# Final-norm tail rewritten: gain row loaded by DMA, last down-projection unit finished one token tile at a time, output scaling shared by two engines

A Trainium2 kernel in raw Bass, reviewed for correctness before it was run.

## The reference

~~~python
import jax, jax.numpy as jnp
from jax import lax
import numpy as np
D_MODEL = 2048
BATCH = 1
SEQ = 256
DEPTH = 2
HEAD_DIM = 128
N_HEADS = D_MODEL // HEAD_DIM
N_SB_HEADS = N_HEADS // 2
N_FOX_HEADS = N_HEADS - N_SB_HEADS
Q_BLOCK = 128
POOL_WINDOWS = (2, 4, 8, 16)
N_POOL_GROUPS = len(POOL_WINDOWS)
POOL_GROUP = D_MODEL // N_POOL_GROUPS
D_FF = ((int(8 * D_MODEL / 3) + 255) // 256) * 256
CONV_WIDTH = 3
N_MOD = 6
EPS = 1e-6
N_ATTN_LAYERS = (DEPTH + 1) // 2
N_POOL_LAYERS = DEPTH // 2
kernel_name = "stickbreak_fox_pool_convffn_adaln"
def rms_norm(x, gain):
    xf = x.astype(jnp.float32)
    y = xf * lax.rsqrt(jnp.mean(xf * xf, axis=-1, keepdims=True) + EPS)
    return (y * gain.astype(jnp.float32)).astype(x.dtype)
def modulate(h, shift, scale):
    return h * (1.0 + scale[:, None, :]) + shift[:, None, :]
def attention_mixer(h, w_in, b_forget, w_out):
    B, S, D = h.shape
    proj = h @ w_in
    qkv = proj[..., :3 * D].reshape(B, S, 3, N_HEADS, HEAD_DIM)
    q = qkv[:, :, 0].transpose(0, 2, 1, 3)
    k = qkv[:, :, 1].transpose(0, 2, 1, 3)
    v = qkv[:, :, 2].transpose(0, 2, 1, 3)
    f_logit = proj[..., 3 * D:].astype(jnp.float32) + b_forget.astype(jnp.float32)
    F = jnp.cumsum(jax.nn.log_sigmoid(f_logit), axis=1).transpose(0, 2, 1)
    nb = S // Q_BLOCK
    q_blocks = q.reshape(B, N_HEADS, nb, Q_BLOCK, HEAD_DIM).transpose(2, 0, 1, 3, 4)
    F_blocks = F.reshape(B, N_FOX_HEADS, nb, Q_BLOCK).transpose(2, 0, 1, 3)
    starts = jnp.arange(nb, dtype=jnp.int32) * Q_BLOCK
    s_idx = jnp.arange(S)
    v_sb, v_fx = v[:, :N_SB_HEADS], v[:, N_SB_HEADS:]
    scale = HEAD_DIM ** -0.5
    def block(args):
        qb, Fq, start = args
        t_idx = start + jnp.arange(Q_BLOCK)
        z = jnp.einsum('bhqd,bhkd->bhqk', qb, k).astype(jnp.float32) * scale
        z_sb, z_fx = z[:, :N_SB_HEADS], z[:, N_SB_HEADS:]
        strict = s_idx[None, :] < t_idx[:, None]
        log_rest = jnp.where(strict, jax.nn.log_sigmoid(-z_sb), 0.0)
        log_after = lax.cumsum(log_rest, axis=3, reverse=True) - log_rest
        w_sb = jnp.where(strict, jnp.exp(jax.nn.log_sigmoid(z_sb) + log_after), 0.0)
        o_sb = jnp.einsum('bhqk,bhkd->bhqd', w_sb.astype(v.dtype), v_sb)
        causal = s_idx[None, :] <= t_idx[:, None]
        logits = z_fx + Fq[..., :, None] - F[:, :, None, :]
        p = jax.nn.softmax(jnp.where(causal, logits, -jnp.inf), axis=-1)
        o_fx = jnp.einsum('bhqk,bhkd->bhqd', p.astype(v.dtype), v_fx)
        return jnp.concatenate([o_sb, o_fx], axis=1)
    out = lax.map(block, (q_blocks, F_blocks, starts))
    out = out.transpose(1, 0, 3, 2, 4).reshape(B, S, D)
    return out @ w_out
def pool_mixer(h, w_pool, pool_scale):
    B, S, D = h.shape
    hf = h.astype(jnp.float32).reshape(B, S, N_POOL_GROUPS, POOL_GROUP)
    cs = jnp.cumsum(hf, axis=1)
    pos = jnp.arange(S)
    diffs = []
    for g, w in enumerate(POOL_WINDOWS):
        c_g = cs[:, :, g]
        lagged = jnp.pad(c_g, ((0, 0), (w, 0), (0, 0)))[:, :S]
        count = jnp.minimum(pos + 1, w).astype(jnp.float32)[None, :, None]
        diffs.append((c_g - lagged) / count - hf[:, :, g])
    d = jnp.stack(diffs, axis=2).astype(h.dtype)
    y = jnp.einsum('bsgc,gce->bsge', d, w_pool).reshape(B, S, D)
    return y * pool_scale
def conv_ffn(h, w_up, conv_w, conv_b, w_down):
    S = h.shape[1]
    u = h @ w_up
    up = jnp.pad(u, ((0, 0), (CONV_WIDTH - 1, 0), (0, 0)))
    y = conv_b
    for i in range(CONV_WIDTH):
        y = y + up[:, i:i + S] * conv_w[i]
    a, g = jnp.split(y, 2, axis=-1)
    return (jax.nn.silu(g) * a) @ w_down
def setup_inputs(seed: int = 0) -> dict:
    key = jax.random.key(seed)
    ks = jax.random.split(key, 16)
    n = jax.random.normal
    D, F2 = D_MODEL, 2 * D_FF
    return {
        "x": n(ks[0], (BATCH, SEQ, D), jnp.float32),
        "c": n(ks[1], (BATCH, D), jnp.float32),
        "w_mod": n(ks[2], (DEPTH, D, N_MOD * D), jnp.float32) * (0.5 * D ** -0.5),
        "b_mod": n(ks[3], (DEPTH, N_MOD * D), jnp.float32) * 0.02,
        "norm_gain": 1.0 + 0.1 * n(ks[4], (DEPTH, 2, D), jnp.float32),
        "w_attn_in": n(ks[5], (N_ATTN_LAYERS, D, 3 * D + N_FOX_HEADS), jnp.float32) * D ** -0.5,
        "b_forget": jax.random.uniform(ks[6], (N_ATTN_LAYERS, N_FOX_HEADS), jnp.float32, 1.0, 4.0),
        "w_attn_out": n(ks[7], (N_ATTN_LAYERS, D, D), jnp.float32) * D ** -0.5,
        "w_pool": n(ks[8], (N_POOL_LAYERS, N_POOL_GROUPS, POOL_GROUP, POOL_GROUP), jnp.float32) * POOL_GROUP ** -0.5,
        "pool_scale": 1.0 + 0.1 * n(ks[9], (N_POOL_LAYERS, D), jnp.float32),
        "w_up": n(ks[10], (DEPTH, D, F2), jnp.float32) * D ** -0.5,
        "conv_w": n(ks[11], (DEPTH, CONV_WIDTH, F2), jnp.float32) * CONV_WIDTH ** -0.5,
        "conv_b": n(ks[12], (DEPTH, F2), jnp.float32) * 0.02,
        "w_down": n(ks[13], (DEPTH, D_FF, D), jnp.float32) * D_FF ** -0.5,
        "final_gain": 1.0 + 0.1 * n(ks[14], (D,), jnp.float32),
    }
def reference(x, c, w_mod, b_mod, norm_gain, w_attn_in, b_forget, w_attn_out, w_pool, pool_scale,
              w_up, conv_w, conv_b, w_down, final_gain):
    cond = jax.nn.silu(c)
    for l in range(DEPTH):
        mod = cond @ w_mod[l] + b_mod[l]
        sh1, sc1, g1, sh2, sc2, g2 = jnp.split(mod, N_MOD, axis=-1)
        h = modulate(rms_norm(x, norm_gain[l, 0]), sh1, sc1)
        i = l // 2
        if l % 2 == 0:
            y = attention_mixer(h, w_attn_in[i], b_forget[i], w_attn_out[i])
        else:
            y = pool_mixer(h, w_pool[i], pool_scale[i])
        x = x + g1[:, None, :] * y
        h = modulate(rms_norm(x, norm_gain[l, 1]), sh2, sc2)
        x = x + g2[:, None, :] * conv_ffn(h, w_up[l], conv_w[l], conv_b[l], w_down[l])
    return rms_norm(x, final_gain)
_drawn_inputs = setup_inputs
def setup_inputs(seed=0):
    import zlib
    import numpy as np
    out = dict(_drawn_inputs(seed))
    spreads = {}
    factors = {'conv_b': 7.199}
    for name, (base, spread) in spreads.items():
        noise = np.random.default_rng([zlib.crc32(name.encode()), seed]).standard_normal(out[name].shape)
        drawn = base * np.exp(spread * noise) if base else spread * noise
        out[name] = __import__('jax').numpy.asarray(drawn.astype(out[name].dtype))
    for name, factor in factors.items():
        out[name] = (out[name] * factor).astype(out[name].dtype)
    return out
~~~

## The kernel before

This version passed the check below.

Parts that the change does not touch are left out, as marked.

~~~python
from contextlib import ExitStack
import concourse.bass as bass
from concourse import mybir
ALU = mybir.AluOpType
ACT = mybir.ActivationFunctionType
F32 = mybir.dt.float32
F32R = mybir.dt.float32r
AX_X = mybir.AxisListType.X
P = 128
NEG = -1.0e30
EPS = 1e-6
ds = bass.ds
def decoder_trunk(nc, x, c, w_mod, b_mod, norm_gain, w_attn_in, b_forget, w_attn_out, w_pool,
                  pool_scale, w_up, conv_w, conv_b, w_down, final_gain, out):
    _, SEQ, D = x.shape
    LAYERS = w_mod.shape[0]
    F2 = w_up.shape[2]
    FF = F2 // 2
    NF = b_forget.shape[1]
    HD = 128
    QT = SEQ // P
    KT = D // P
    FT = FF // P
    FT2 = 2 * FT
    assert SEQ == 256 and D == 2048 and LAYERS == 2 and NF == 8 and FT == 44
    SCALE = float(HD) ** -0.5
    NH = D // HD
    NSB = NH - NF
    UNIT_K, UNIT_N = 4, 512
    Q_QKV, Q_OUT, Q_UP, Q_DOWN = 12, 4, 2 * FT // 4, FT // 4
    QUAD_OUT = Q_QKV
    QUAD_FFN = [Q_QKV + Q_OUT, Q_QKV + Q_OUT + Q_UP + Q_DOWN + 1]
    QUAD_POOL = QUAD_FFN[1] - 1
    QUADS = QUAD_FFN[1] + Q_UP + Q_DOWN
    UNITS = 4 * QUADS
    START = 24
    H0 = START
    BLOCKS = [(0, 4), (4, 4), (8, 3)]
    G_OUT = Q_QKV
    G_FFN = [G_OUT + 4, G_OUT + 4 + 2 * 11 + 12 + 4]
    G_POOL = G_FFN[1] - 4
    CHUNKS = w_mod.shape[2] // 512
    SH1, SC1, G1, SH2, SC2, G2 = [16 * n for n in range(6)]
    with ExitStack() as ctx:
        def sb(name, shape, dt=F32):
            return ctx.enter_context(nc.sbuf_tensor(name, shape, dt))
        def sem(name):
            return ctx.enter_context(nc.semaphore(name))
# ... lines 49 to 89 left out
        ps = ctx.enter_context(nc.psum_tensor("ps", [P, 8, 512], F32))
# ... lines 91 to 96 left out
        k1 = held1[:, 0:1024].rearrange("p (h t) -> p h t", h=4)
        q1 = held1[:, 1024:2048].rearrange("p (h t) -> p h t", h=4)
        v1 = held1[:, 2048:3072].rearrange("p (a n) -> p a n", a=QT)
        k3 = held0[:, 2048:3072].rearrange("p (h t) -> p h t", h=4)
        K_OF, Q_OF, V_OF = (kT, k1, kT, k3), (qT, q1, qT, qT), (vv, v1, vv, vv)
        att = work[:, 3072:3072 + 8 * 384].rearrange("p (b n) -> p b n", b=8)
        ya = work[:, 0:1024].rearrange("p (t n) -> p t n", t=4)
        yg = work[:, 1024:2048].rearrange("p (t n) -> p t n", t=4)
        zs = work[:, 0:2048].rearrange("p (b a n) -> p b a n", b=2, a=QT)
        xn = work[:, 0:2048].rearrange("p (s a n) -> p s a n", s=2, a=QT)
        tmpn = work[:, 2048:3072].rearrange("p (t n) -> p t n", t=4)
        junk = work[:, 2048:3072].rearrange("p (a n) -> p a n", a=QT)
        gated = work[:, 3072:4096].rearrange("p (a n) -> p a n", a=QT)
        grow_out = work[:, 0:2048]
        grow_mlp = work[:, 4096:6144]
        o_tok = raw[:, 0:2, :]
        CWcol = lambda l, i: (3 + 3 * l + i) * P
        CBcol = lambda l: (9 + l) * P
        GAIN, PSC, FGAIN = 16, 80, 96
        def mod_slot(c_all, j):
            if isinstance(c_all, int) and c_all < 2 and j >= 4:
                return early[:, 4 * c_all + j - 4]
            if extra(c_all, j):
                if j == 7:
                    return pmat[:, 0:3, :].rearrange("p g n -> p (g n)")[:, 0:1024].rearrange("p (k n) -> p k n", k=2)
                return work[:, 1024 * (j - 1):1024 * j].rearrange("p (k n) -> p k n", k=2)
            return mraw[:, j % 4]
        def extra(c_all, j):
            return isinstance(c_all, int) and 2 <= c_all < 8 and j >= 5
        def mod_landing(c_all, j):
            if isinstance(c_all, int) and c_all < 2:
# ... lines 128 to 136 left out
        def gate_bank(c_all):
            return 4 if c_all >= 44 else SUM_BANK[c_all]
        def bank_tile(g2, t):
            return ps[:, 2 * g2 + t // 2, (t % 2) * 256:(t % 2) * 256 + 256]
        def wide_bank(block, half):
            return (4 * (block % 2) + 4 * half) % 8
        def pool_bank(gr, a):
            return ps[:, 4 + 2 * (gr % 2) + a, :]
        ROWS = [112, 96, 96] + [FT2] * 8
        XD = [0, 0, 24, 32, 56]
        T_BANKS = {1: ((4, 5), (6, 7), (4, 5), (6, 7)), 2: ((4, 5), (6, 7), (4, 5), (6, 7)),
                   3: ((4, 5), (6, 7), (4, 5), (6, 7))}
        GATE_BANKS = (4, 5, 6, 7)
# ... lines 150 to 205 left out
        p_ready = sem("p_ready")
        att_free = sem("att_free")
        o_done = sem("o_done")
        o_hi = sem("o_hi")
        o_lo = sem("o_lo")
        conv_act = sem("conv_act")
        conv_tap = sem("conv_tap")
        low_out = sem("low_out")
        taps_done = sem("taps_done")
        silu_done = sem("silu_done")
        gg_ready = sem("gg_ready")
        ghi_ready = sem("ghi_ready")
        glo_ready = sem("glo_ready")
        pool_y = sem("pool_y")
        pool_res = sem("pool_res")
        y_ready = sem("y_ready")
        dve_step = sem("dve_step")
        s_out = sem("out_stored")
        SCHED = {}
        for hg in range(4):
            base = 24 + 8 * hg
            if hg == 0:
                a, b, o = [1, 1, 3, 4], [3, 4, 5, 6], [5, 6, 8, 9]
            elif hg < 3:
                a, b, o = [0, 1, 3, 4], [2, 3, 5, 6], [4, 5, 7, 8]
            else:
                a, b, o = [0, 0, 1, 1], [2, 2, 3, 3], [4, 4, 5, 5]
            for n in range(4):
                for kind, at in (("z", a[n]), ("c", b[n]), ("o", o[n])):
                    SCHED.setdefault(base + at, []).append((kind, 4 * hg + n))
        ORDER = {"z": 0, "c": 1, "o": 2}
        for v in SCHED.values():
            v.sort(key=lambda s: (ORDER[s[0]], s[1]))
        ALLOC = {}
# ... lines 240 to 259 left out
        def qkv_done(pos):
            return pos // 4 if START <= pos < 48 and pos % 4 == 3 else None
        def split_at(q, j):
            u = 4 * q + j
            if isinstance(u, int) and u < START:
# ... lines 265 to 273 left out
        OUT_UNITS = [(0, 0), (0, 1), (0, 2), (1, 0), (1, 1), (1, 2), (0, 3), (1, 3)] + \
# ... lines 275 to 278 left out
        CH_MLP = 20
        COST = {"z": (1.0, 0.65), "c": (0.55, 1.08), "o": (0.35, 0.65)}
        COST_F = {"z": (1.9, 1.55), "c": (0.45, 0.33), "o": (0.35, 0.65)}
        FREE = {}
# ... lines 283 to 288 left out
        MOD_AT = {pos: [] for pos in range(POS0, 64)}
# ... lines 290 to 300 left out
        G_LAST = CH_MLP - 3
        def column_of(ch):
            return ch if ch < 8 else ch + 4 if ch < CH_MLP - 4 else ch - 8
        ROW_AT = {}
        MOD_SUM = {}
# ... lines 306 to 314 left out
        SUM_INSIDE = (31, 38)
# ... lines 316 to 320 left out
        MODS = {pos: 8 + sum(1 for p in range(pos) if mod_sum_at(p) is not None) for pos in range(64)}
        DOWN = [(0, 0), (0, 1), (0, 2), (1, 0), (1, 1), (1, 2), (0, 3), (1, 3)] + \
               [(cg, ks) for cg in (2, 3) for ks in range(4)]
        DOWN_RES = {6: 0, 7: 1, 11: 2, 15: 3}
        LAST_DOWN = [(0, 0), (0, 1), (1, 0), (1, 1), (0, 2), (1, 2),
                     (2, 0), (2, 1), (2, 2), (3, 0), (3, 1), (3, 2)]
        LAST_RES = {4: 0, 5: 1, 8: 2, 11: 3}
        STEPS, SUM_STEPS = [], {}
# ... lines 329 to 341 left out
        WORK = ([0.0] + [1.28] * 15) * ((44 - CH_MLP) // 2)
        MLP_AT, MLP_SUM = {}, {}
# ... lines 344 to 358 left out
        SUM_BANK = {MLP_SUM[v]: SUM_STEPS[v] for v in MLP_SUM}
        PAIRS = (44 - CH_MLP) // 2
# ... lines 361 to 372 left out
        C_IDENT, C_ONES = 2, 3
        C_MASKS = C_ONES + 6 + 2 + 6
        C_POOL = C_MASKS + sum(1 + (2 << gr) - 1 + 4 + 2 for gr in range(4))
        block = ctx.enter_context(nc.Block())
        @block.sync
        def _(sp):
# ... lines 379 to 391 left out
            def load(q, j, src):
# ... lines 393 to 396 left out
                elif isinstance(q, int) and 4 * q + j < START + 4:
# ... lines 398 to 400 left out
                    if u % 6 >= 3:
                        sp.wait_ge(lo_ready, split_at(u // 4, u % 4)[0] + 2)
                    else:
                        sp.wait_ge(sub_used, 2 * u + 2)
                else:
                    sp.wait_ge(lo_ready, 8 * q + 2 * j - 6 - H0)
                sp.dma_start(raw[:, j % 4, :].rearrange("p (k n) -> p k n", k=UNIT_K),
                             src.rearrange("(k p) n -> p k n", p=P)).then_inc(raw_landed[j % 4], 16)
            for pos in range(48):
                if pos == 4:
                    with nc.allow_non_contiguous_dma("the eight forget columns, the bias on every partition"):
                        sp.dma_start(wf[:, :, :], w_attn_in[0, :, 3 * D:3 * D + NF]
                                     .rearrange("(k p) n -> p k n", p=P)).then_inc(s_wf, 16)
                        sp.dma_start(bfb[:, :], b_forget[0:1, :].to_broadcast([P, NF])).then_inc(s_wf, 16)
                hg, kind, ks = qkv_unit(pos)
                col = {"q": 0, "k": D, "v": 2 * D}[kind] + 512 * hg
                load(pos // 4, pos % 4, w_attn_in[0, 512 * ks:512 * ks + 512, col:col + 512])
            for n, (cg, ks) in enumerate(OUT_UNITS):
                if n == 6:
                    sp.wait_ge(z_done, NH)
                    sp.dma_start(grow_out[:, 512:2048], b_mod[0:1, 2 * D + 512:3 * D].to_broadcast([P, D - 512])).then_inc(gate_bias, 16)
                load(QUAD_OUT + n // 4, n % 4,
                     w_attn_out[0, 512 * ks:512 * ks + 512, 512 * cg:512 * cg + 512])
            for l in range(LAYERS):
# ... lines 425 to 428 left out
                def gate_bias_row():
                    sp.dma_start(grow_mlp, b_mod[l:l + 1, 5 * D:6 * D].to_broadcast([P, D])).then_inc(gate_bias, 16)
                if l == 0:
                    sp.wait_ge(o_lo, NH)
                    gate_bias_row()
                for g0, n in BLOCKS:
# ... lines 435 to 438 left out
                    if own:
                        sp.wait_ge(pool_res, 8)
                        gate_bias_row()
                    with sp.Fori(own, n) as i:
                        for half in range(2):
                            for ks in range(4):
                                load(q + 2 * i + half, ks,
                                     w_up[l, 512 * ks:512 * ks + 512, ds(half * FF + 512 * g0 + 512 * i, 512)])
                    q += 2 * n
                    if n == 4:
                        for u in range(16):
                            cg, ks = DOWN[u]
                            load(q + u // 4, u % 4,
                                 w_down[l, 512 * (g0 + ks):512 * (g0 + ks) + 512, 512 * cg:512 * cg + 512])
                        q += 4
                    else:
                        for u in range(12):
                            cg, ks = LAST_DOWN[u]
                            load(q + u // 4, u % 4,
                                 w_down[l, 512 * (g0 + ks):512 * (g0 + ks) + 512, 512 * cg:512 * cg + 512])
                        q += 3
            for b in range(8):
                k0, a = 4 * (b // 2), b % 2
                sp.wait_ge(y_ready, b + 1)
                sp.dma_start(out[0, a * P:(a + 1) * P, k0 * P:(k0 + 4) * P],
                             o_tok[:, a, k0 * P:(k0 + 4) * P]).then_inc(s_out, 16)
            sp.wait_ge(s_out, 16 * 8)
        @block.gpsimd
        def _(pool):
            steps = [0]
            def const(ins):
                ins.then_inc(consts, 1)
                steps[0] += 1
            def select(t, cmp, fill, base, cm, step):
                pool.wait_ge(consts, steps[0])
                const(pool.affine_select(out=t, in_=t, compare_op=cmp, fill=fill, base=base,
                                         pattern=[[step, t.shape[-1]]], channel_multiplier=cm))
            def land(l, c_l, j, slot, landed):
                pool.dma_start(slot, w_mod[l, 256 * j:256 * j + 256, ds(512 * c_l, 512)]
                               .rearrange("(k p) n -> p k n", p=P)).then_inc(landed, 16)
            def early_piece(c_all, c_l, j):
# ... lines 480 to 595 left out
        def _(pe):
            mm = nc.tensor.matmul
            def sub(q, j, h, k, last_half, first, act_hi, act_lo, g2):
                low, s0 = split_at(q, j)
                pe.wait_ge(lo_ready, low + h + 1)
                s = (s0 + h) % 4
                for kk in range(2):
# ... lines 603 to 610 left out
                i.then_inc(sub_used, 1)
            def unit(q, j, k0, first, last, act_hi, act_lo, g2, h_need=None, sum_of=None):
                for h in range(2):
                    if h_need is not None:
                        pe.wait_ge(hlo_ready, h_need + k0 + 2 * h + 2)
                    if h and sum_of is not None:
                        mod_sum(*sum_of)
                    sub(q, j, h, k0 + 2 * h, last and h == 1, first and h == 0, act_hi, act_lo, g2)
            def unit_wide(q, j, k0, first, last, bank, h_need):
                for half in range(2):
                    pe.wait_ge(hlo_ready, h_need + k0 + 2 * half + 2)
                    low_at, s0 = split_at(q, j)
                    pe.wait_ge(lo_ready, low_at + half + 1)
                    s = (s0 + half) % 4
                    for wide in ((True, False), (False, True))[half]:
# ... lines 626 to 636 left out
                    i.then_inc(sub_used, 1)
            def unit_tok(q, j, k0, first, last, act_hi, act_lo, g2, h_need=None):
                for h in range(2):
                    if h_need is not None:
                        pe.wait_ge(hlo_ready, h_need + k0 + 2 * h + 2)
                    low, s0 = split_at(q, j)
                    pe.wait_ge(lo_ready, low + h + 1)
                    s = (s0 + h) % 4
                    for kk in range(2):
                        k = k0 + 2 * h + kk
                        for a in range(QT):
                            o = ps[:, 2 * g2 + a, :]
                            ah, al = (w[:, k, a * P:(a + 1) * P] for w in (act_hi, act_lo))
                            st = first and h == 0 and kk == 0
                            sp_ = last and h == 1 and kk == 1
                            mm(o, ah, w_hi[:, s, kk, :], start=st, stop=False)
                            mm(o, ah, w_lo[:, s, kk, :], start=False, stop=False)
                            i = mm(o, al, w_hi[:, s, kk, :], start=False, stop=sp_)
                    i.then_inc(sub_used, 1)
            def unit_raw(pos):
                hg, kind, ks = qkv_unit(pos)
                slot, j = "kqv".index(kind), pos % 4
                pe.wait_ge(raw_landed[j], 16 * (pos // 4 + 1))
                for kk in range(UNIT_K):
                    k = 4 * ks + kk
                    pe.wait_ge(t_ready, k + 1)
                    st, sp_ = part_first(pos) and kk == 0, part_last(pos) and kk == 3
                    w = raw[:, j, UNIT_N * kk:UNIT_N * kk + UNIT_N]
                    if kind == "v":
                        for a in range(QT):
                            i = mm(ps[:, 2 * slot + a, :], xnT[:, k, a * P:(a + 1) * P], w, start=st, stop=sp_)
                    else:
                        for t in range(4):
                            i = mm(bank_tile(slot, t), w[:, t * P:(t + 1) * P], xnT[:, k, :],
                                   start=st and t % 2 == 0, stop=sp_, skip_group_check=True)
                    if kk % 2:
                        i.then_inc(sub_used, 1)
            def group_slot_free(g):
                pe.wait_ge(bank0_free, g - 1)
                pe.wait_ge(bank1_free, g - 1)
            def mod_sum(c_all, a, o_written):
                pe.wait_ge(mod_added, c_all + 1)
# ... lines 679 to 703 left out
            def out_gate_sum(ch):
                pe.wait_ge(mod_added, ch + 1)
                pe.wait_ge(mod_ready, ch)
                mm(ps[:, row_bank(ch), :], ones[:, :], macc[:, (ch + 1) % 2, 0, :],
                   start=True, stop=True).then_inc(mod_red, 1)
            def gate_rows(col, banks=GATE_BANKS):
                for cg, bank in enumerate(banks):
                    for t in range(4):
                        i = mm(ps[:, bank, t * P:(t + 1) * P], col(4 * cg + t).to_broadcast([P, P]), ident[:, :],
                               start=True, stop=True)
                    i.then_inc(gate_fill, 1)
            def transposes(n, c):
                pe.wait_ge(xn_dve, 4 * n + c - 3)
# ... lines 717 to 905 left out
            def mlp(l):
                q, g, nm, step = QUAD_FFN[l], G_FFN[l], 2 * l + 1, 0
                for block, (g0, n) in enumerate(BLOCKS):
# ... lines 909 to 933 left out
                    g += 2 * n
                    slot = wide_bank(block, 0) // 2
                    order = DOWN if n == 4 else LAST_DOWN
                    if l == 0:
                        sums_read(step)
                    for u, (cg, ks) in enumerate(order):
                        if ks == 0:
                            group_slot_free(g + cg)
                        if l == 0 and step in MLP_SUM:
                            group_slot_free(g + 1)
                            chunk_sum(step)
                        elif l == 1 and block == 0 and u == 2:
                            group_slot_free(g + 1)
                            gate_sum(47, 0)
                        pe.wait_ge(glo_ready, 2 * (11 * l + g0 + ks + 1))
                        unit_tok(q + u // 4, u % 4, 4 * ks, ks == 0, ks == n - 1, g_hi, g_lo, slot + cg % 2)
                        step += 1
                    q += 4
                    g += 4
            mlp(0)
            pe.wait_ge(gps_ready, 1)
            pe.wait_ge(t_ready, 2 * KT)
            pe.wait_ge(mod_ready, 44)
            gate_rows(lambda k: gps[:, k:k + 1])
            group_slot_free(G_POOL + 1)
            transposes(2, 0)
            transposes(2, 1)
            def pool_project(gr):
                group_slot_free(G_POOL + gr)
                unit_tok(QUAD_POOL, gr, 4 * gr, True, True, h_hi, h_lo, gr % 2, h_need=2 * KT)
            def pool_tokens(gr):
                pe.wait_ge(bank0_free, G_POOL + gr + 1)
                pe.wait_ge(bank1_free, G_POOL + gr + 1)
                pe.wait_ge(t_ready, 2 * KT + 12 + 4 * (gr % 2))
                if gr >= 2:
# ... lines 969 to 971 left out
                mm(pool_bank(gr, 1), pmat[:, gr, P:2 * P], z0, start=True, stop=False)
                mm(pool_bank(gr, 1), pmat[:, gr, 2 * P:3 * P], z1, start=False, stop=True).then_inc(pool_y, 1)
            pe.wait_ge(consts, C_POOL)
            pool_project(0)
            transposes(2, 2)
            pool_project(1)
            transposes(2, 3)
            pool_tokens(0)
            pool_project(2)
            pool_tokens(1)
            pool_project(3)
            pool_tokens(2)
            pool_tokens(3)
            group_slot_free(G_POOL + 5)
            transposes(3, 0)
            transposes(3, 1)
            mlp(1)
            pe.wait_ge(gate_ready, 5)
            gate_rows(lambda k: prm[:, FGAIN + k:FGAIN + k + 1])
        @block.scalar
        def _(act):
            def A(o, i, f, **kw):
                return nc.scalar.activation(o, i, f, **kw)
            def split(q, j):
                act.wait_ge(raw_landed[j % 4], 16 * (q + j // 4 + 1))
                for h in range(2):
                    if slots_used(q, j, h) is not None:
                        act.wait_ge(sub_used, slots_used(q, j, h))
                    A(w_hi[:, (split_at(q, j)[1] + h) % 4, :, :],
                      raw[:, j % 4, h * 1024:(h + 1) * 1024].rearrange("p (k n) -> p k n", k=2),
                      ACT.Copy).then_inc(hi_ready, 1)
            def first_products(c_all, a, red):
                act.wait_ge(*mod_landing(c_all, 0))
                if red is not None:
                    act.wait_ge(mod_red, red)
                for kk in range(2):
                    A(macc[:, a, kk, :], mraw[:, 0, kk, :], ACT.Copy,
                      scale=cond[:, kk:kk + 1]).then_inc(mod_first, 1)
            def pair_start(i):
                act.wait_ge(*pair_landing(i, 0))
                act.wait_ge(mod_red, max(CH_MLP + 2 * i - 2, CH_MLP - 1))
                A(pair_whole(i), pair_slot(0), ACT.Copy, scale=cond[:, 0:1]).then_inc(pair_first, 1)
            def squares(n, cg):
                for a in range(QT):
                    if n == 0:
                        act.wait_ge(s_x, 16)
                    else:
                        act.wait_ge(x_done, XD[n] + 2 * cg + a + 1)
                        act.wait_ge(sq_ready, 8 * n + 2 * cg + a - 1)
                    A(raw[:, 2 + a, 512 * cg:512 * cg + 512] if n == 0 else junk[:, a, :],
                      x_tok[:, a, 512 * cg:512 * cg + 512], ACT.Square,
                      accum_out=ssq[:, n, a, cg:cg + 1]).then_inc(sq_ready, 1)
            def root(n):
                act.wait_ge(ms_ready, n + 1)
                A(nrm[:, n, 2, :], nrm[:, n, 1, :], ACT.Sqrt).then_inc(rt_ready, 1)
            def sqrt_table():
                A(scrap[:, :], ones[:, 0:1], ACT.Sqrt)
            def out_gate_copy():
                act.wait_ge(gate_fill, 1)
                act.wait_ge(z_done, NH)
                A(grow_out[:, 0:512], ps[:, 5, :], ACT.Copy).then_inc(gate_ready, 1)
            def gate_copy(cg):
                act.wait_ge(gate_fill, cg + 2)
                A(grow_mlp[:, 512 * cg:512 * cg + 512], ps[:, GATE_BANKS[cg], :], ACT.Copy).then_inc(gate_ready, 1)
            def normalized(n, c):
                if c >= 2:
                    act.wait_ge(x_t, 8 * n + 2 * c - 2)
                A(xn[:, c % 2, 1, :], x_tok[:, 1, 512 * c:512 * c + 512], ACT.Copy,
                  scale=nrm[:, n, 3, 1:2]).then_inc(xn_act, 1)
            def modulate(n, tiles=range(KT)):
                for t in tiles:
                    act.wait_ge(t_ready, n * KT + t + 1)
                    A(h_hi[:, t, :], tmpn[:, t % 4, :] if n else xnT[:, t, :], ACT.Copy).then_inc(hhi_ready, 1)
            act.wait_ge(c_t, 1)
            A(cond[:, :], ps[:, 7, 0:KT], ACT.Silu).then_inc(cond_s, 1)
# ... lines 1047 to 1279 left out
                            sqrt_table()
                        if last_block and u < 11 and u in LAST_RES:
                            squares(2 * l + 2, LAST_RES[u])
                        step += 1
                    q += 4
                    g += 2 * n + 4
            boundary(1, None, (16, 1), (16, 2))
            mlp(0)
            boundary(2, 1, (QUAD_POOL, 1), None)
            pool_evict(2)
            pool_evict(3)
            for cg in range(3):
                squares(3, cg)
            boundary(3, None, (QUAD_FFN[1], 1), (QUAD_FFN[1], 2))
            mlp(1)
            squares(4, 3)
            root(4)
        @block.vector
        def _(dve):
            V = nc.vector
            steps = [0]
            def step(ins):
                ins.then_inc(dve_step, 1)
                steps[0] += 1
                dve.wait_ge(dve_step, steps[0])
            def split(q, j, halves=(0, 1)):
                for h in halves:
                    high, s0 = split_at(q, j)
                    dve.wait_ge(hi_ready, high + h + 1)
                    if slots_used(q, j, h) is not None:
                        dve.wait_ge(sub_used, slots_used(q, j, h))
                    s = (s0 + h) % 4
                    V.tensor_tensor(w_lo[:, s, :, :],
                                    raw[:, j % 4, h * 1024:(h + 1) * 1024].rearrange("p (k n) -> p k n", k=2),
                                    w_hi[:, s, :, :].bitcast(F32), ALU.subtract).then_inc(lo_ready, 1)
            def piece(c_all, j, a):
                if j:
                    dve.wait_ge(*mod_landing(c_all, j))
                    for kk in range(2):
# ... lines 1319 to 1323 left out
                        V.scalar_tensor_tensor(macc[:, a, kk, :], mod_slot(c_all, j)[:, kk, :], cond[:, k:k + 1],
                                               macc[:, a, kk, :], ALU.mult, ALU.add).then_inc(mod_acc, 1)
                if j == 7:
                    dve.wait_ge(mod_acc, 14 * since(c_all) + 14)
                    V.tensor_tensor(macc[:, a, 0, :], macc[:, a, 0, :], macc[:, a, 1, :],
                                    ALU.add).then_inc(mod_added, 1)
            def pair_step(i, p):
                if p:
# ... lines 1332 to 1336 left out
                    V.scalar_tensor_tensor(pair_whole(i), pair_slot(p), cond[:, p:p + 1], pair_whole(i),
                                           ALU.mult, ALU.add).then_inc(pair_acc, 1)
            def mod_bias(c_all, l, c_l):
                dve.wait_ge(mod_red, c_all + 1)
                V.tensor_tensor(mods[:, ds(4 * c_l + 96 * l, 4)], ps[:, 7, 256:260],
                                prm[:, ds(P * (1 + l) + 4 * c_l, 4)], ALU.add).then_inc(mod_ready, 1)
            def gate_row(c_all):
                cg = c_all % 4
                dve.wait_ge(mod_red, c_all + 1)
                dve.wait_ge(gate_bias, 32 if c_all < 24 else 48)
                V.tensor_tensor(grow_mlp[:, 512 * cg:512 * cg + 512], ps[:, gate_bank(c_all), :],
                                grow_mlp[:, 512 * cg:512 * cg + 512], ALU.add).then_inc(mod_ready, 1)
            def out_gate_row(ch):
                cg = ch - G_LAST + 1
# ... lines 1351 to 1556 left out
            def gate_product(p):
                for b in range(2):
                    dve.wait_ge(silu_done, 2 * p + b + 1)
                    V.tensor_tensor(yg[:, 2 * b:2 * b + 2, :], yg[:, 2 * b:2 * b + 2, :],
                                    ya[:, 2 * b:2 * b + 2, :], ALU.mult).then_inc(gg_ready, 1)
            def gated_lo(p, i):
                for b in range(2):
                    dve.wait_ge(ghi_ready, 2 * p + b + 1)
                    V.tensor_tensor(g_lo[:, 4 * i + 2 * b:4 * i + 2 * b + 2, :], yg[:, 2 * b:2 * b + 2, :],
                                    g_hi[:, 4 * i + 2 * b:4 * i + 2 * b + 2, :].bitcast(F32),
                                    ALU.subtract).then_inc(glo_ready, 1)
            def low_add(groups, bank):
                for b in range(2):
                    dve.wait_ge(low_out, 2 * groups + b + 1)
                    V.tensor_tensor(low[:, 2 * b:2 * b + 2, :], ps[:, bank + 2 * b:bank + 2 * b + 2, 0:SEQ],
                                    low[:, 2 * b:2 * b + 2, :], ALU.add).then_inc((bank0_free, bank1_free)[b], 1)
            def earlier_taps(l, dst, first_tile, c0, g):
                for b in range(2):
                    dve.wait_ge((bank0_free, bank1_free)[b], g + 1)
                    dve.wait_ge(conv_act, c0 + 2 * b + 2)
                    for tap, sh in ((1, 1), (0, 2)):
# ... lines 1578 to 1585 left out
                    i.then_inc(taps_done, 1)
            def chunk_pieces(step):
                for i, p in MLP_AT[step]:
                    pair_step(i, p)
            def chunk_row(step):
                c = MLP_SUM.get(step - 1)
                if c is not None and c < 24:
                    gate_row(c)
            def chunk_bias(step):
                c = MLP_SUM.get(step - 1)
                if c is not None and c >= 24:
                    dve.wait_ge(col_ready, c - 23)
                    at = P * (1 + c // CHUNKS) + 4 * (c % CHUNKS)
                    V.tensor_tensor(mods[:, 96 + 4 * (c - 24):96 + 4 * (c - 24) + 4], colsum[:, c % 2, :],
                                    prm[:, at:at + 4], ALU.add).then_inc(mod_ready, 1)
            def mlp(l):
                q, g, step = QUAD_FFN[l], G_FFN[l], 0
                gates, before = (mod_ready, 24 * (l + 1)), 32 * l + 8
                for block, (g0, n) in enumerate(BLOCKS):
                    def pair_end(i, j):
                        p = g0 + i
                        if j == 0:
                            earlier_taps(l, yg, 4 * p + FT, 8 * (11 * l + p) + 4, g + 2 * i + 1)
                        elif j == 1:
                            dve.wait_ge(taps_done, 4 * (11 * l + p) + 2)
                            gate_product(11 * l + p)
                        elif j == 2:
                            gated_lo(11 * l + p, i)
                    for i in range(n):
                        p = g0 + i
                        for j in range(8):
# ... lines 1617 to 1642 left out
                    for u in range(12 if last_block else 16):
# ... lines 1644 to 1646 left out
                        if l == 0 and last_block and u == 8:
                            dve.wait_ge(mod_ready, 24 + 12)
                            V.tensor_tensor(gps[:, :], mods[:, 96 + G1:96 + G1 + KT], prm[:, PSC:PSC + KT],
                                            ALU.mult).then_inc(gps_ready, 1)
                            norm_gain_vec(2)
                        if not last_block or (u < 11 if l == 0 else 4 * q + u + 2 < UNITS):
                            split(q + (u + 2) // 4, (u + 2) % 4)
                        if l == 0:
                            chunk_bias(step)
                        if u < 3:
                            pair_end(n - 1, u)
                        if l == 1 and block == 0 and u == 2:
                            gate_row(47)
                        if block == 0 and u == 3:
                            dve.wait_ge(mod_ready, 24 * (l + 1))
                        cg = (LAST_RES if last_block else DOWN_RES).get(u)
                        if cg is not None:
                            residual(g + 2 * n + cg, 8 * q + 2 * u + 2, slot + cg % 2, grow_mlp, 512 * cg, gates,
                                     before + 2 * cg)
                        step += 1
                    before += 8
                    q += 4
                    g += 2 * n + 4
            def boundary(n, second, third):
                norm_stats(n)
                norm_rstd(n)
                normalized(n, 0)
                normalized(n, 1)
                modulate(n, range(0, 4))
                normalized(n, 2)
                normalized(n, 3)
                split(*second)
# ... lines 1679 to 1687 left out
            def pool_evict(u):
# ... lines 1689 to 1693 left out
                else:
                    dve.wait_ge(x_t, 2 * 8 + 2 * u + 6)
                V.tensor_copy(zs[:, u % 2, 1, :], ps[:, 2 * (u % 2) + 1, :]).then_inc(bank1_free, 1)
            boundary(1, (16, 1), (16, 2))
            dve.sem_inc(gg_ready, 1)
            mlp(0)
            boundary(2, (QUAD_POOL, 1), None)
            def pool_residual(gr):
                dve.wait_ge(pool_y, gr + 1)
                dve.wait_ge(gate_ready, 5)
                dve.wait_ge(x_done, 32 + 2 * gr)
                for a in range(QT):
                    V.tensor_tensor(gated[:, a, :], pool_bank(gr, a), grow_mlp[:, 512 * gr:512 * gr + 512],
                                    ALU.mult).then_inc(pool_res, 1)
                for a in range(QT):
                    dve.wait_ge(pool_res, 2 * gr + a + 1)
                    V.tensor_tensor(x_tok[:, a, 512 * gr:512 * gr + 512], x_tok[:, a, 512 * gr:512 * gr + 512],
                                    gated[:, a, :], ALU.add).then_inc(x_done, 1)
            norm_gain_vec(3)
            pool_residual(0)
            pool_evict(2)
            pool_residual(1)
            pool_evict(3)
            pool_residual(2)
            pool_residual(3)
            boundary(3, (QUAD_FFN[1], 1), (QUAD_FFN[1], 2))
            mlp(1)
            norm_stats(4)
            norm_rstd(4)
            for b in range(8):
                cg, a = b // 2, b % 2
                if a == 0:
                    dve.wait_ge(gate_fill, 5 + cg + 1)
                V.scalar_tensor_tensor(o_tok[:, a, 512 * cg:512 * cg + 512], x_tok[:, a, 512 * cg:512 * cg + 512],
                                       nrm[:, 4, 3, a:a + 1], ps[:, 4 + cg, :], ALU.mult, ALU.mult).then_inc(y_ready, 1)
_INS = ["x", "c", "w_mod", "b_mod", "norm_gain", "w_attn_in", "b_forget", "w_attn_out", "w_pool",
        "pool_scale", "w_up", "conv_w", "conv_b", "w_down", "final_gain"]
def kernel(**inputs):
    import numpy as np
    import concourse.bacc as bacc
    from concourse import mybir as mb
    from concourse.bass_utils import run_bass_kernel_spmd
    nc = bacc.Bacc("TRN2", target_bir_lowering=False, num_devices=1, dynamic_dma_scratch_size=8192)
    arrays, args = {}, []
    for name in _INS:
        a = np.ascontiguousarray(inputs[name])
        arrays[f"in_{name}"] = a
        args.append(nc.dram_tensor(f"in_{name}", a.shape, mb.dt.from_np(a.dtype), kind="ExternalInput").ap())
    shape = tuple(inputs["x"].shape)
    args.append(nc.dram_tensor("out_0", shape, mb.dt.from_np(np.dtype("float32")), kind="ExternalOutput").ap())
# ... lines 1744 to 1747 left out
~~~

## The change

The change shortens the end of the kernel, from the last down-projection unit to the output stores. The final gain now arrives as a broadcast DMA row in `work[:, 0:2048]` instead of going through PE and PSUM, so three quarters of the output can be multiplied by it before the statistics exist. The last unit runs token tile 0 to completion before tile 1 and signals each through `tail_done`. The residual, square and root of tile 0 can then overlap the matmuls of tile 1, with the scaling split between ScalarE and VectorE.

~~~diff
--- before.py
+++ after.py
@@ -108,8 +108,9 @@
         junk = work[:, 2048:3072].rearrange("p (a n) -> p a n", a=QT)
         gated = work[:, 3072:4096].rearrange("p (a n) -> p a n", a=QT)
         grow_out = work[:, 0:2048]
         grow_mlp = work[:, 4096:6144]
+        gain_row = work[:, 0:2048]
         o_tok = raw[:, 0:2, :]
         CWcol = lambda l, i: (3 + 3 * l + i) * P
         CBcol = lambda l: (9 + l) * P
         GAIN, PSC, FGAIN = 16, 80, 96
@@ -217,9 +218,16 @@
         ghi_ready = sem("ghi_ready")
         glo_ready = sem("glo_ready")
         pool_y = sem("pool_y")
         pool_res = sem("pool_res")
-        y_ready = sem("y_ready")
+        y_act = sem("y_act")
+        y_dve = sem("y_dve")
+        s_gain = sem("s_gain")
+        tail_done = sem("tail_done")
+        tail_ms = sem("tail_ms")
+        tail_rt = sem("tail_rt")
+        tail_rn = sem("tail_rn")
+        y_pre = sem("y_pre")
         dve_step = sem("dve_step")
         s_out = sem("out_stored")
         SCHED = {}
         for hg in range(4):
@@ -456,13 +464,15 @@
                             cg, ks = LAST_DOWN[u]
                             load(q + u // 4, u % 4,
                                  w_down[l, 512 * (g0 + ks):512 * (g0 + ks) + 512, 512 * cg:512 * cg + 512])
                         q += 3
+            sp.wait_ge(glo_ready, 2 * 11 * LAYERS)
+            sp.dma_start(gain_row, final_gain.rearrange("(o n) -> o n", o=1).to_broadcast([P, D])).then_inc(s_gain, 16)
             for b in range(8):
-                k0, a = 4 * (b // 2), b % 2
-                sp.wait_ge(y_ready, b + 1)
-                sp.dma_start(out[0, a * P:(a + 1) * P, k0 * P:(k0 + 4) * P],
-                             o_tok[:, a, k0 * P:(k0 + 4) * P]).then_inc(s_out, 16)
+                a, cg = b // 4, b % 4
+                sp.wait_ge(y_dve if cg % 2 else y_act, b // 2 + 1)
+                sp.dma_start(out[0, a * P:(a + 1) * P, 512 * cg:512 * cg + 512],
+                             o_tok[:, a, 512 * cg:512 * cg + 512]).then_inc(s_out, 16)
             sp.wait_ge(s_out, 16 * 8)
         @block.gpsimd
         def _(pool):
             steps = [0]
@@ -652,8 +662,22 @@
                             mm(o, ah, w_hi[:, s, kk, :], start=st, stop=False)
                             mm(o, ah, w_lo[:, s, kk, :], start=False, stop=False)
                             i = mm(o, al, w_hi[:, s, kk, :], start=False, stop=sp_)
                     i.then_inc(sub_used, 1)
+            def unit_by_tokens(q, j, k0, g2):
+                low, s0 = split_at(q, j)
+                for a in range(QT):
+                    for h in range(2):
+                        if a == 0:
+                            pe.wait_ge(lo_ready, low + h + 1)
+                        for kk in range(2):
+                            k, s = k0 + 2 * h + kk, (s0 + h) % 4
+                            o = ps[:, 2 * g2 + a, :]
+                            ah, al = (w[:, k, a * P:(a + 1) * P] for w in (g_hi, g_lo))
+                            mm(o, ah, w_hi[:, s, kk, :], start=False, stop=False)
+                            mm(o, ah, w_lo[:, s, kk, :], start=False, stop=False)
+                            i = mm(o, al, w_hi[:, s, kk, :], start=False, stop=h == 1 and kk == 1)
+                    i.then_inc(tail_done, 1)
             def unit_raw(pos):
                 hg, kind, ks = qkv_unit(pos)
                 slot, j = "kqv".index(kind), pos % 4
                 pe.wait_ge(raw_landed[j], 16 * (pos // 4 + 1))
@@ -945,9 +969,12 @@
                         elif l == 1 and block == 0 and u == 2:
                             group_slot_free(g + 1)
                             gate_sum(47, 0)
                         pe.wait_ge(glo_ready, 2 * (11 * l + g0 + ks + 1))
-                        unit_tok(q + u // 4, u % 4, 4 * ks, ks == 0, ks == n - 1, g_hi, g_lo, slot + cg % 2)
+                        if l == 1 and block and u == len(order) - 1:
+                            unit_by_tokens(q + u // 4, u % 4, 4 * ks, slot + cg % 2)
+                        else:
+                            unit_tok(q + u // 4, u % 4, 4 * ks, ks == 0, ks == n - 1, g_hi, g_lo, slot + cg % 2)
                         step += 1
                     q += 4
                     g += 4
             mlp(0)
@@ -985,10 +1012,8 @@
             group_slot_free(G_POOL + 5)
             transposes(3, 0)
             transposes(3, 1)
             mlp(1)
-            pe.wait_ge(gate_ready, 5)
-            gate_rows(lambda k: prm[:, FGAIN + k:FGAIN + k + 1])
         @block.scalar
         def _(act):
             def A(o, i, f, **kw):
                 return nc.scalar.activation(o, i, f, **kw)
@@ -1291,10 +1316,28 @@
             for cg in range(3):
                 squares(3, cg)
             boundary(3, None, (QUAD_FFN[1], 1), (QUAD_FFN[1], 2))
             mlp(1)
-            squares(4, 3)
-            root(4)
+            def last_square(a):
+                act.wait_ge(x_done, XD[4] + 6 + a + 1)
+                act.wait_ge(sq_ready, 8 * 4 + 6 + a - 1)
+                A(junk[:, a, :], x_tok[:, a, 1536:2048], ACT.Square, accum_out=ssq[:, 4, a, 3:4]).then_inc(sq_ready, 1)
+            def last_root(a):
+                act.wait_ge(tail_ms, a + 1)
+                A(nrm[:, 4, 2, a:a + 1], nrm[:, 4, 1, a:a + 1], ACT.Sqrt).then_inc(tail_rt, 1)
+            def scaled_out(a, cg):
+                act.wait_ge(tail_rn, a + 1)
+                act.wait_ge(y_pre, 2 * cg + a + 1)
+                A(o_tok[:, a, 512 * cg:512 * cg + 512], o_tok[:, a, 512 * cg:512 * cg + 512], ACT.Copy,
+                  scale=nrm[:, 4, 3, a:a + 1]).then_inc(y_act, 1)
+            last_square(0)
+            last_root(0)
+            scaled_out(0, 0)
+            last_square(1)
+            scaled_out(0, 2)
+            last_root(1)
+            scaled_out(1, 0)
+            scaled_out(1, 2)
         @block.vector
         def _(dve):
             V = nc.vector
             steps = [0]
@@ -1597,8 +1640,9 @@
                     dve.wait_ge(col_ready, c - 23)
                     at = P * (1 + c // CHUNKS) + 4 * (c % CHUNKS)
                     V.tensor_tensor(mods[:, 96 + 4 * (c - 24):96 + 4 * (c - 24) + 4], colsum[:, c % 2, :],
                                     prm[:, at:at + 4], ALU.add).then_inc(mod_ready, 1)
+            tail_at = {}
             def mlp(l):
                 q, g, step = QUAD_FFN[l], G_FFN[l], 0
                 gates, before = (mod_ready, 24 * (l + 1)), 32 * l + 8
                 for block, (g0, n) in enumerate(BLOCKS):
@@ -1659,9 +1703,11 @@
                             gate_row(47)
                         if block == 0 and u == 3:
                             dve.wait_ge(mod_ready, 24 * (l + 1))
                         cg = (LAST_RES if last_block else DOWN_RES).get(u)
-                        if cg is not None:
+                        if l == 1 and last_block and u == 11:
+                            tail_at.update(slot=slot + 1, g=g + 2 * n + 3)
+                        elif cg is not None:
                             residual(g + 2 * n + cg, 8 * q + 2 * u + 2, slot + cg % 2, grow_mlp, 512 * cg, gates,
                                      before + 2 * cg)
                         step += 1
                     before += 8
@@ -1717,16 +1763,53 @@
             pool_residual(2)
             pool_residual(3)
             boundary(3, (QUAD_FFN[1], 1), (QUAD_FFN[1], 2))
             mlp(1)
-            norm_stats(4)
-            norm_rstd(4)
-            for b in range(8):
-                cg, a = b // 2, b % 2
-                if a == 0:
-                    dve.wait_ge(gate_fill, 5 + cg + 1)
-                V.scalar_tensor_tensor(o_tok[:, a, 512 * cg:512 * cg + 512], x_tok[:, a, 512 * cg:512 * cg + 512],
-                                       nrm[:, 4, 3, a:a + 1], ps[:, 4 + cg, :], ALU.mult, ALU.mult).then_inc(y_ready, 1)
+            def gained(cg):
+                for a in range(QT):
+                    dve.wait_ge(x_done, XD[4] + 2 * cg + a + 1)
+                    V.tensor_tensor(o_tok[:, a, 512 * cg:512 * cg + 512], x_tok[:, a, 512 * cg:512 * cg + 512],
+                                    gain_row[:, 512 * cg:512 * cg + 512], ALU.mult).then_inc(y_pre, 1)
+            def last_gate(a):
+                dve.wait_ge(tail_done, a + 1)
+                V.tensor_tensor(gated[:, a, :], ps[:, 2 * tail_at["slot"] + a, :], grow_mlp[:, 1536:2048],
+                                ALU.mult).then_inc((bank0_free, bank1_free)[a], 1)
+            def last_add(a):
+                dve.wait_ge((bank0_free, bank1_free)[a], tail_at["g"] + 1)
+                V.tensor_tensor(x_tok[:, a, 1536:2048], x_tok[:, a, 1536:2048], gated[:, a, :],
+                                ALU.add).then_inc(x_done, 1)
+            def last_stats(a):
+                dve.wait_ge(sq_ready, 8 * 4 + 7 + a)
+                step(V.reduce_sum(nrm[:, 4, 0, a:a + 1], ssq[:, 4, a:a + 1, :], AX_X))
+                V.tensor_scalar(nrm[:, 4, 1, a:a + 1], nrm[:, 4, 0, a:a + 1], 1.0 / D, EPS,
+                                ALU.mult, ALU.add).then_inc(tail_ms, 1)
+            def last_rstd(a):
+                dve.wait_ge(tail_rt, a + 1)
+                V.reciprocal(nrm[:, 4, 3, a:a + 1], nrm[:, 4, 2, a:a + 1]).then_inc(tail_rn, 1)
+            def scaled_out(a):
+                dve.wait_ge(tail_rn, a + 1)
+                V.tensor_scalar(o_tok[:, a, 512:1024], o_tok[:, a, 512:1024], nrm[:, 4, 3, a:a + 1], None,
+                                ALU.mult).then_inc(y_dve, 1)
+            def last_out(a):
+                dve.wait_ge(x_done, XD[4] + 7 + a)
+                V.scalar_tensor_tensor(o_tok[:, a, 1536:2048], x_tok[:, a, 1536:2048], nrm[:, 4, 3, a:a + 1],
+                                       gain_row[:, 1536:2048], ALU.mult, ALU.mult).then_inc(y_dve, 1)
+            dve.wait_ge(s_gain, 16)
+            for cg in range(3):
+                gained(cg)
+            last_gate(0)
+            last_add(0)
+            last_stats(0)
+            last_gate(1)
+            last_rstd(0)
+            last_add(1)
+            dve.wait_ge(y_pre, 6)
+            scaled_out(0)
+            last_stats(1)
+            last_out(0)
+            last_rstd(1)
+            scaled_out(1)
+            last_out(1)
 _INS = ["x", "c", "w_mod", "b_mod", "norm_gain", "w_attn_in", "b_forget", "w_attn_out", "w_pool",
         "pool_scale", "w_up", "conv_w", "conv_b", "w_down", "final_gain"]
 def kernel(**inputs):
     import numpy as np
~~~

## The check

The check is the build for the chip, then a run in the instruction-level simulator with its race detector on. The run must end, and the outputs must be finite and agree with the reference within bounds. The ways it can end:

A. it passes
B. a data race: two accesses to the same memory (SBUF, PSUM or DRAM) that nothing orders, a PSUM bank conflict among them
C. a semaphore race: a wait that different increments can meet, or an increment or clear that is not ordered with a wait and can change what the wait sees
D. deadlock or hang: instructions wait on each other for ever, whether the build finds the cycle, the simulator stops, or the run times out
E. NaN or inf turns up in an output or on the way
F. wrong values: finite, but they differ from the reference by more than the check allows
G. a read of memory that was never written or still holds another tile's data, or an access out of bounds
H. the build refuses the kernel: no space, an operand or instruction that the hardware rules do not allow, or a check of the builder such as low-precision accumulation
I. the chip stops the program with an error

## The review, before the run

**Checked and found safe**

- `gain_row` lies over `ya` and `yg`. SP waits `glo_ready` for 44 = 2·11·2, which is the last `gated_lo`. That follows ACT's read of `yg` (`ghi_ready`) and the product that reads `ya`. VectorE waits `s_gain` before it reads the row.
- `o_tok` is `raw` slots 0 and 1, last loaded for units 8 and 9. VectorE's split waited `hi_ready` for both and read them itself, and VectorE's later waits on its own `bank0_free` and `bank1_free` increments in the residual of column group 2 cover those reads before `gained` writes.
- `gated` is reused in `last_gate`. `gained(2)` has already waited `x_done` up to 56+4+2 = 62, so the adds of column group 2 are done.
- Bank indices agree: block 2 has `slot` 0, so `tail_at` gives slot 1, banks 2 and 3. `tail_at["g"]+1` matches the total of frees.
- `sq_ready` reaches 39 and 40 for `last_stats(0)` and `last_stats(1)`. `tail_ms`, `tail_rt` and `tail_rn` each get one increment per tile, in order.
- `y_act` is produced as (0,0), (0,2), (1,0), (1,2). `y_dve` is produced as (0,1), (0,3), (1,1), (1,3). SP's `b // 2 + 1` matches both.
- `scaled_out` on either engine waits for `y_pre` and `tail_rn`. `last_out` waits `x_done` 63+a.

**Least trusted: where `unit_by_tokens` is chosen**

PE uses `if l == 1 and block and u == len(order) - 1`. `BLOCKS` has three entries, so `block` is true for 1 and for 2. The new unit therefore runs twice in layer 1: block 1 at u=15 (`DOWN`, 16 units) and block 2 at u=11 (`LAST_DOWN`, 12 units). VectorE's matching test is `l == 1 and last_block and u == 11`, which fires once.

*Effect on `sub_used`.* The block 1 call gives two increments to `tail_done` and none to `sub_used`. Let N0 be the count expected at the end of block 1. VectorE's ordinary residual there waits for N0, but `sub_used` stands at N0−2.

PE can still go on. Unit 0 of block 2 was split at u=14, its banks 0–3 are free, and `group_slot_free` needs only column group 2's release. That unit raises `sub_used` to N0, and the residual passes one unit late.

Every later `sub_used` wait is met one unit late too. The split of unit u+2 then needs unit u+1 finished instead of unit u. In the visible code this slows the pipeline without closing a cycle. The last requirement, the split of u=11, is met by u=10. Some ACT and VectorE code is left out, so a hang is possible but not shown.

*Effect on `tail_done`.* After block 1 the semaphore is already 2. The tail does `dve.wait_ge(tail_done, a + 1)`, which is 1 and then 2. Both thresholds are met before the real last unit begins; that unit only brings the count to 3 and 4.

`last_gate(0)` and `last_gate(1)` then read `ps[:, 2 * tail_at["slot"] + a, :]`, banks 2 and 3. PE's u=11 matmuls accumulate into those same banks with `start=False`.

Nothing else orders them. The u=11 unit gives no `sub_used` increment. VectorE's latest knowledge of PE, from the slot wait when it splits u=11, reaches u=10 at most. `s_gain`, `x_done` and `y_pre` say nothing of u=11.

The six `gained` multiplies may delay VectorE enough for tile 0 to look right, but delay is not order. A detector that follows semaphores sees a PSUM read unordered against PE writes. The Trainium skill's PSUM page says that two engines on one bank and quadrant at once raise a collision and that a colliding read returns wrong data. If the reads are early, the last 512 columns lose part of their sum.

Only PE increments `tail_done`, in order, so this is a wait threshold passed too early and not a semaphore race. The PE condition needs `block == 2`.

**Chances:** A 3%, B 70%, C 3%, D 16%, E 1%, F 5%, G 1%, H 1%, I 0%.

Forecast: B

## The result

The version failed with a data race.

~~~text
PsumBankConflict: PSUM bank conflict (core 0): DVE READ(ps) and the earlier PE WRITE(ps) both use PSUM bank 2, partitions 0-31, and nothing orders them: the earlier instruction is PE instruction #10316 and engine DVE is only synchronized with PE instructions through #10310. Two engines may not access one 2048-byte PSUM bank within the same 32-partition quadrant at the same time, reads included and whether or not their bytes overlap (here partitions 0-127 on PE and 0-127 on DVE): the bank is one single-ported RAM per partition and the hardware does not arbitrate. On trn2 the NEFF runs to completion and NRT reports TRAINIUM_NC_ERROR_TYPE_PSUM_COLLISION (NRT_EXEC_COMPLETED_WITH_ERR, code 1004), a colliding read can return corrupted data and a colliding Activation or DVE write is mostly dropped; measured for every pairing of a PE write, an Activation read or write and a DVE read or write in one block, clean across quadrants and across banks. Order the two with a semaphore wait, or put them on different banks. (neuron-cc's scheduler fences such pairs, in a pass concourse does not run; Tile serializes the accesses to each PSUM bank.)
Prior Instruction I-13790 :  PE Matmult out=[dt.float32@ps_set+1024:[[4096, 128], [1, 512]]] in=[dt.float32r@w_hi_set+2560:[[4096, 128], [1, 512]], dt.float32r@g_lo_set+2304:[[4096, 128], [1, 128]]] start_tensor_calc=False stop_tensor_calc=False tile_size=(128, 128) tile_position=(0, 0) 
Current Instruction I-22506 : DVE TensorTensor wait:S[tail_done]>=1 out=[dt.float32@work_set+3072:[[6144, 128], [1, 512]]] in=[dt.float32@ps_set+1024:[[4096, 128], [1, 512]], dt.float32@work_set+5632:[[6144, 128], [1, 512]]] op=AluOpType.mult  update:S[bank0_free]++1
~~~

## The repair

A later version passed the same check. Against the failing version:

~~~diff
--- before.py
+++ after.py
@@ -964,19 +964,19 @@
                         if ks == 0:
                             group_slot_free(g + cg)
                         if l == 0 and step in MLP_SUM:
                             group_slot_free(g + 1)
                             chunk_sum(step)
                         elif l == 1 and block == 0 and u == 2:
                             group_slot_free(g + 1)
                             gate_sum(47, 0)
                         pe.wait_ge(glo_ready, 2 * (11 * l + g0 + ks + 1))
-                        if l == 1 and block and u == len(order) - 1:
+                        if l == 1 and n == 3 and u == 11:
                             unit_by_tokens(q + u // 4, u % 4, 4 * ks, slot + cg % 2)
                         else:
                             unit_tok(q + u // 4, u % 4, 4 * ks, ks == 0, ks == n - 1, g_hi, g_lo, slot + cg % 2)
                         step += 1
                     q += 4
                     g += 4
             mlp(0)
             pe.wait_ge(gps_ready, 1)
             pe.wait_ge(t_ready, 2 * KT)
~~~

## Why

**The fault.** PE chooses the new unit with `if l == 1 and block and u == len(order) - 1`. `BLOCKS = [(0, 4), (4, 4), (8, 3)]` gives `block` the values 0, 1 and 2, so the test holds twice in layer 1: in block 1 at u=15 and in block 2 at u=11. VectorE's side, `if l == 1 and last_block and u == 11`, holds once.

**Order of events.**

1. In block 1, u=15, PE runs `unit_by_tokens`. It increments `tail_done` twice and `sub_used` not at all. `tail_done` is now 2.
2. Block 2 runs with `sub_used` two short, so each later wait on it is met one unit later than planned.
3. In the tail VectorE executes `dve.wait_ge(tail_done, a + 1)` in `last_gate(0)`. The threshold 1 was met by block 1, so the wait says nothing of block 2's last unit.
4. `last_gate(0)` reads bank 2 with nothing to order it after block 2's last unit, whose matmuls accumulate into that bank.

**Matching the message.**

- The DVE instruction waits `S[tail_done]>=1`. It writes `work_set+3072`, which is `gated[:, 0, :]`, and reads `work_set+5632` = 4096+1536, which is `grow_mlp[:, 1536:2048]`. It updates `bank0_free`. That is `last_gate(0)`.
- It reads `ps_set+1024`, which is bank 2. In block 2 `slot` is 0 and cg=3 selects slot 1, so banks 2 and 3.
- The PE write goes to the same bank. Its `g_lo_set+2304` is 9·256, so k=9 and token tile 0. `LAST_DOWN[11]` is (3, 2), so k0=8, and k=9 is h=0, kk=1. The `g_lo` product is the third matmul of that pair and the sixth of tile 0's twelve.
- u=5, (1, 2), also writes k=9 into bank 2, but the numbers point to u=11. VectorE is synchronized through #10310 and the write is #10316, six later. That fits #10310 as the last matmul of u=10, if waits take no number of their own. The slot wait before VectorE's split of u=11, met one unit late, orders VectorE after exactly u=10, if `slots_used`, which is left out, asks for the unit two before.
- Block 1's u=15 is excluded as the conflicting write: its banks are 6 and 7 and its k0 is 12.

**The repair.** The only changed line is `if l == 1 and n == 3 and u == 11:`. Only the third block has n=3, so `unit_by_tokens` runs once, as the last unit. `tail_done` then reaches 1 only after all twelve matmuls of tile 0, and 2 only after tile 1's. VectorE may read bank 2 while PE writes bank 3.

Block 1's u=15 goes back to `unit_tok`, which restores its two `sub_used` increments. The new condition cures the fault: the read is now ordered after the writes it depends on. The real last unit still gives no `sub_used` increment, and the repaired version passes with that.

The gain row, the new output order, the split of scaling between engines and the statistics semaphores are unchanged by the repair and had no part in the fault.

**What is not settled.** The failing run stopped at the conflict, so no output values from it are shown. VectorE did reach `last_gate(0)`, so the missing `sub_used` increments had not hung it by then. Whether another cure would also pass, such as keeping the double call and waiting for `tail_done` 3 and 4, is not run.

## On a chip

It can do harm on a chip. The code lets VectorE read an unfinished accumulation, so the last 512 output columns can lose part of their sum. The Trainium skill's PSUM page adds that a VectorE read meeting a TensorE write in one bank and quadrant raises a collision error (status 1004) and mostly returns wrong data.

## The review in hindsight

The review named the cause, the place and the letter. The deciding step was to take `block` in the PE condition as a number and list its values: "`block` is true for 1 and for 2". It then set that beside VectorE's own test, which "fires once".

From there it counted `tail_done` to 2 after block 1 and compared that with the thresholds 1 and 2 in `last_gate`. It also asked what else could order VectorE behind u=11, and concluded that the slot wait "reaches u=10 at most". The message agrees: VectorE is synchronized through #10310, six PE instructions before the conflicting matmul.

The hang it kept at 16% did not come before the conflict. Its trace of `sub_used` being met one unit late is consistent with the run, which got as far as `last_gate(0)`.

## What to carry to other kernels

When a special last step is selected separately on two engines, write out for each engine the exact trips on which its condition holds; a bare loop index that counts from 0, used as a truth value, selects every trip but the first. A semaphore meant for one trip must still be below its first threshold when that trip begins, so count every increment over the whole loop. When a replacement routine signals a different semaphore, check also which waits relied on the increments it no longer gives.
